# A change to a kernel

A Trainium2 kernel in Tile. Each change is traced through the code before it is run; then its result is given, and at the end why.

## The inputs

From the reference program:

~~~python
D_MODEL = 1024
BATCH = 1
SEQ = 512
DEPTH = 1
CHUNK = 64
S5_WIDTH = 512
S5_GROUP = 16
S5_GROUPS = S5_WIDTH // S5_GROUP
S5_STATE = 64
DT_MIN = 1e-3
DT_MAX = 1e-1
MLA_HEADS = 8
QK_NOPE = 64
QK_ROPE = 32
V_HEAD = 64
Q_LORA = 384
KV_LORA = 256
ROPE_THETA = 10000.0
Q_BLOCK = 128
SGU_WIDTH = 512
SGU_GROUPS = 4
SGU_CHUNK = 128
N_BRANCH = 3
BRANCH_WIDTH = 512
FF_HIDDEN = -(-8 * D_MODEL // (3 * 256)) * 256
DEEPNORM_ALPHA = (2 * DEPTH) ** 0.25
DEEPNORM_BETA = (8 * DEPTH) ** -0.25
LN_EPS = 1e-5
RMS_EPS = 1e-6
NEG_INF = -1e30
IN_WIDTHS = (S5_WIDTH, Q_LORA, KV_LORA, QK_ROPE, SGU_WIDTH, SGU_WIDTH, N_BRANCH * D_MODEL)
IN_OFFSETS = tuple(int(o) for o in np.cumsum(IN_WIDTHS)[:-1])
IN_WIDTH = sum(IN_WIDTHS)
kernel_name = 'hybrid_s5_mla_sgu_deepnorm_adaln'
_first_inputs = setup_inputs
_narrow_inputs = setup_inputs
~~~

The reference program's inputs, by name, type and shape:

~~~text
x: float32 [1, 512, 1024]
c: float32 [1, 1024]
w_ada: float32 [1, 1024, 6144]
b_ada: float32 [1, 6144]
w_in: float32 [1, 1024, 5280]
b_in: float32 [1, 5280]
s5_lambda_re: float32 [1, 32, 64]
s5_lambda_im: float32 [1, 32, 64]
s5_log_dt: float32 [1, 32]
s5_b_re: float32 [1, 32, 64, 16]
s5_b_im: float32 [1, 32, 64, 16]
s5_c_re: float32 [1, 32, 16, 64]
s5_c_im: float32 [1, 32, 16, 64]
s5_d: float32 [1, 512]
s5_w_glu: float32 [1, 512, 512]
s5_b_glu: float32 [1, 512]
mla_q_norm: float32 [1, 384]
mla_w_q_up: float32 [1, 384, 768]
mla_kv_norm: float32 [1, 256]
mla_w_kv_up: float32 [1, 256, 1024]
sgu_ln_g: float32 [1, 512]
sgu_ln_b: float32 [1, 512]
sgu_w_s: float32 [1, 4, 128, 128]
sgu_b_s: float32 [1, 4, 128]
w_branch: float32 [1, 3, 512, 1024]
w_out: float32 [1, 1024, 1024]
ln1_g: float32 [1, 1024]
ln1_b: float32 [1, 1024]
ffn_w_in: float32 [1, 1024, 5632]
ffn_w_out: float32 [1, 2816, 1024]
ln2_g: float32 [1, 1024]
ln2_b: float32 [1, 1024]
~~~

## The kernel

This version passes the check below. Parts that the changes do not touch are left out, as marked.

~~~python
import math
from contextlib import ExitStack
import numpy as np
import concourse.bass as bass
import concourse.tile as tile
from concourse import mybir
from concourse.masks import make_identity
from concourse._compat import with_exitstack
F32 = mybir.dt.float32
F32R = mybir.dt.float32r
I32 = mybir.dt.int32
AF = mybir.ActivationFunctionType
ALU = mybir.AluOpType
AX = mybir.AxisListType
PSUM = bass.MemoryType.PSUM
P = 128
N = 512
D = 1024
KD = 8
NT = 4
FF = 2816
KF = 22
HEADS = 8
ALPHA = 2.0 ** 0.25
SCALE = 96.0 ** -0.5
LN_EPS = 1e-5
RMS_EPS = 1e-6
NEG = -1e30
GELU_C = math.sqrt(2.0 / math.pi)
PAIRS = 16
CH = 128
PB = 4
INF = float("inf")
COLS = {}
# ... lines 35 to 40 left out
NCOL = _o
G0 = 7 * P
N4, N2 = 37, 9
LABELS = None
def ts(i, n=P):
    return slice(i * n, (i + 1) * n)
class Planner:
    class Engine:
        def __init__(self, plan, eng, name):
            self.plan, self.eng, self.name, self.free = plan, eng, name, 0.0
        def __getattr__(self, method):
            fn = getattr(self.eng, method)
            def call(*a, **kw):
                r = fn(*a, **kw)
                self.plan.issued(self, method, a, kw)
                if LABELS is not None:
                    import sys
                    fr = sys._getframe(1)
                    while fr.f_code.co_filename == __file__ and fr.f_code.co_name in (
                            "call", "run", "mm3", "hi_copy", "split", "fire", "rsqrt", "any_tt"):
                        fr = fr.f_back
                    LABELS[r.ins.name] = (fr.f_lineno, self.name, method)
                return r
            return call
    class Recorder:
        def __init__(self, plan):
            self.plan, self.ops = plan, []
            self.V, self.S, self.G, self.T, self.Y, self.X = (
                Planner.Rec(self, e) for e in (plan.V, plan.S, plan.G, plan.T, plan.Y, None))
        def drop(self, *tiles):
            self.ops.append((None, self.plan.drop, tiles, {}))
        def run(self, ahead=0.4):
            plan = self.plan
            ops, self.ops = self.ops, []
            for eng, method, a, kw in ops:
                if eng is None and not isinstance(method, str):
                    method(*a)
                    continue
                e = eng
                if e is None:
                    e = min((plan.V, plan.G), key=lambda q: max(q.free, plan.optime(method, a, kw)) + plan.cost(q, method, a, kw))
                yield lambda: max(plan.optime(method, a, kw) - (0.1 if e is plan.T else ahead), 0 if e is plan.T else e.free - 0.5)
                getattr(e, method)(*a, **kw)
    class Rec:
        def __init__(self, rec, eng):
            self.rec, self.eng = rec, eng
        def __getattr__(self, method):
            return lambda *a, **kw: self.rec.ops.append((self.eng, method, a, kw))
    class Pool:
        def __init__(self, tags, reserve):
            self.slots = [dict(tag=t, last=0.0, cls=None, name=None) for t in tags]
            self.reserve = reserve
        def room(self, cls):
            free = [s["last"] for s in self.slots if s["cls"] is None]
            kept = 0
            for c, n in self.reserve.items():
                if c != cls:
                    kept += max(0, n - sum(s["cls"] == c for s in self.slots))
            return min(free) if len(free) > kept else INF
    LAT = 0.12
    def __init__(self, nc, tc, sb, ps):
        self.nc, self.tc, self.sb, self.ps = nc, tc, sb, ps
        E = Planner.Engine
        self.V, self.S, self.G = E(self, nc.vector, "V"), E(self, nc.scalar, "S"), E(self, nc.gpsimd, "G")
        self.T, self.Y = E(self, nc.tensor, "T"), E(self, nc.sync, "Y")
        self.dma_free = 0.0
        self.ready, self.last, self.avail, self.owner = {}, {}, {}, {}
        self.tasks = []
        self.pools = {"s4": Planner.Pool([f"a{i}" for i in range(N4)], {"w": 9}),
                      "s2": Planner.Pool([f"c{i}" for i in range(N2)], {"m": 3}),
                      "ps": Planner.Pool([f"b{i}" for i in range(8)], {"m": 4})}
    def take(self, pool, cls, name, shape=None, dt=F32):
        p = self.pools[pool]
        s = min((s for s in p.slots if s["cls"] is None), key=lambda s: s["last"])
        s["cls"], s["name"] = cls, name
        if shape is None:
            shape = (P, 1024) if pool == "s4" else (P, 512)
        t = (self.ps if pool == "ps" else self.sb).tile(list(shape), dt, tag=s["tag"], name=name, bufs=1)
        self.avail[t.tensor.name] = s["last"]
        self.owner[t.tensor.name] = s
        return t
    def get(self, pool, cls, name, shape=None, dt=F32):
        yield lambda: self.pools[pool].room(cls)
        return self.take(pool, cls, name, shape, dt)
    def drop(self, *tiles):
        for t in tiles:
            s = self.owner[t.tensor.name]
            assert s["cls"] is not None
            s["cls"], s["name"] = None, None
    def keys(self, ap):
        n = ap.tensor.name
        if ap.space not in (bass.MemoryType.SB, PSUM):
            return [(n, 0)]
        dims = ap.ap
        off = ap.offset % dims[0][0] if dims[0][0] else ap.offset
        end = off + sum(s * (c - 1) for s, c in dims[1:])
        return [(n, i) for i in range(off // 512, end // 512 + 1)]
    @staticmethod
    def operands(a, kw):
        out = [kw["out"]] if "out" in kw else [a[0]]
        rest = list(a if "out" in kw else a[1:]) + [v for k, v in kw.items() if k not in ("out", "accum_out")]
        if kw.get("accum_out") is not None:
            out.append(kw["accum_out"])
        return out, [v for v in rest if isinstance(v, bass.AP)]
    def optime(self, method, a, kw):
        outs, ins = self.operands(a, kw)
        t = 0.0
        for ap in ins:
            for k in self.keys(ap):
                t = max(t, self.ready.get(k, 0.0))
        for ap in outs:
            t = max(t, self.avail.get(ap.tensor.name, 0.0))
            for k in self.keys(ap):
                t = max(t, self.last.get(k, 0.0))
        return t
# ... lines 156 to 177 left out
    def issued(self, e, method, a, kw):
        outs, ins = self.operands(a, kw)
        t = max(e.free, self.optime(method, a, kw))
        if e.name == "Y":
# ... lines 182 to 185 left out
            end = self.dma_free + 2.0
        else:
            end = e.free = t + self.cost(e, method, a, kw)
        lat = 0.0 if e.name == "T" else self.LAT
        for ap in ins:
            for k in self.keys(ap):
# ... lines 192 to 195 left out
        for ap in outs:
            for k in self.keys(ap):
                self.ready[k] = end + (0.0 if e.name == "T" and kw.get("stop") is False else max(lat, self.LAT))
                self.last[k] = max(self.last.get(k, 0.0), end)
            if ap.tensor.name in self.owner:
                s = self.owner[ap.tensor.name]
                s["last"] = max(s["last"], end)
    def when(self, *aps):
        return lambda: max([self.ready.get(k, 0.0) for ap in aps for k in self.keys(ap)] + [0.0])
    def spawn(self, gen, prio):
        t = dict(gen=gen, prio=prio, cond=lambda: 0.0, n=len(self.tasks))
        self.tasks.append(t)
        self.tasks.sort(key=lambda t: t["prio"])
    def run(self):
        while self.tasks:
            now = self.T.free
            best = None
            for t in self.tasks:
                c = t["cond"]()
                if c <= now:
                    best = t
                    break
                if best is None or c < best[0]:
                    best = (c, t)
            if isinstance(best, tuple):
                assert best[0] < INF, ("stuck", [(t["gen"].__name__, t["gen"].gi_frame.f_lineno) for t in self.tasks],
                                        {k: [s["name"] for s in p.slots] for k, p in self.pools.items()})
                self.T.free = max(self.T.free, best[0])
                best = best[1]
            try:
                best["cond"] = next(best["gen"]) or (lambda: 0.0)
            except StopIteration:
                self.tasks.remove(best)
class Event:
    def __init__(self):
        self.done = False
    def set(self):
        self.done = True
    def __call__(self):
        return 0.0 if self.done else INF
@with_exitstack
def hybrid_kernel(ctx: ExitStack, tc: tile.TileContext, a: dict, out: bass.AP, dbg=None):
    nc = tc.nc
    sb = ctx.enter_context(tc.tile_pool(name="sb", bufs=1))
    ps = ctx.enter_context(tc.tile_pool(name="ps", bufs=1, space=PSUM))
    dr = ctx.enter_context(tc.tile_pool(name="dr", bufs=1, space=bass.MemoryType.DRAM))
    ctx.enter_context(tc.manual_schedule())
    pl = Planner(nc, tc, sb, ps)
    V, S, G, T, Y = pl.V, pl.S, pl.G, pl.T, pl.Y
    get, take, drop, when, spawn = pl.get, pl.take, pl.drop, pl.when, pl.spawn
    HI, MID, LOW, MAIN, FILL = 0, 1, 2, 3, 4
    def fixed(name, shape, dt=F32):
        return sb.tile(list(shape), dt, tag=name, name=name, bufs=1)
    def small(name, shape, bufs=4):
        return sb.tile(list(shape), F32, tag=name, name=name, bufs=bufs)
    def f(ap):
        return ap.bitcast(F32)
    def dump(name, ap):
        if dbg is not None and name in dbg:
            Y.dma_start(dbg[name], ap)
    def hi_copy(o, i, eng=None):
        if eng is None:
            eng = min((S, G), key=lambda q: max(q.free, pl.optime("", (o, i), {})) + (0.0009 if q is S else 0.0011) * i.free_size())
        if eng is S:
            S.activation(o, i, AF.Copy)
        else:
            G.tensor_scalar(o, i, 1.0, 0.0, op0=ALU.mult, op1=ALU.add)
    def split(x, hi, lo, eng=None):
        hi_copy(hi, x, eng)
        V.tensor_tensor(lo, x, f(hi), op=ALU.subtract)
    def mm3(o, w, x, start, stop):
        T.matmul(o, w[0], x[0], start=start, stop=False)
        T.matmul(o, w[0], x[1], start=False, stop=False)
        T.matmul(o, w[1], x[0], start=False, stop=stop)
    def sl(w, s):
        return w[0][:, s], w[1][:, s]
    def pair(t):
        return t[:, 0], t[:, 1]
    class Load:
        def __init__(self, src, n):
            self.src, self.n, self.hi, self.lo, self.done = src, n, None, None, Event()
        def fetch(self, cls):
            self.raw = yield from get("s4", cls, "wr")
            Y.dma_start(self.raw[:, :self.n], self.src)
        def parts(self, cls, lo_eng=None):
            yield lambda: when(self.raw[:, :self.n])() - 0.3
            self.hi = yield from get("s4", cls, "wh", dt=F32R)
            self.lo = yield from get("s4", cls, "wl", dt=F32R)
            n = self.n
            hi_copy(self.hi[:, :n], self.raw[:, :n])
            (lo_eng or V).tensor_tensor(self.lo[:, :n], self.raw[:, :n], f(self.hi[:, :n]), op=ALU.subtract)
            drop(self.raw)
            self.done.set()
        def wait(self):
            yield self.done
            yield when(self.hi[:, :self.n], self.lo[:, :self.n])
            return self.hi, self.lo
        def free(self):
            drop(self.hi, self.lo)
    def load(src, n, cls="x", prio=None):
        w = Load(src, n)
        def task():
            yield from w.fetch(cls)
            yield from w.parts(cls)
        spawn(task(), HI if prio is None else prio)
        return w
    stream = []
    state = dict(fetched=0, split=0, used=0, raws=3, pairs=3)
    def streamer_fetch():
        for i, w in enumerate(stream):
            yield lambda: 0.0 if i - state["split"] < state["raws"] else INF
            yield from w.fetch("w")
    def streamer_split():
        for i, w in enumerate(stream):
            yield lambda: 0.0 if hasattr(w, "raw") and i - state["used"] < state["pairs"] else INF
            yield from w.parts("w")
            state["split"] = i + 1
    pos = [0]
    def next_w(src):
        w = stream[pos[0]]
        assert w.src is src, (pos[0],)
        pos[0] += 1
        yield from w.wait()
        return w
    def done_w(w):
        w.free()
        state["used"] += 1
    srcs = {}
    def src(name, *idx):
        if (name, idx) not in srcs:
            ap = a[name]
            for i in idx:
                ap = ap[i]
            srcs[name, idx] = ap
        return srcs[name, idx]
    def plan_w(name, *idx):
        stream.append(Load(src(name, *idx), 1024))
# ... lines 333 to 361 left out
    def col(n, i=0, k=1):
        return cols[:, COLS[n] + i:COLS[n] + i + k]
# ... lines 364 to 371 left out
    V.tensor_scalar(cact, cact, 0.5, None, op0=ALU.mult)
# ... lines 373 to 379 left out
    AB = fixed("AB", [P, 2, KD])
    du = dr.tile([4, P, 4, CH], F32, name="du")
    dy = dr.tile([4, P, 4, CH], F32, name="dy")
    def hk(k):
        return hT[0][:, k, :], hT[1][:, k, :]
    def htok(k, t):
        return hT[0][:, k, ts(t)], hT[1][:, k, ts(t)]
    def rsqrt(e, y, v, shape):
        t = small("rs_t", shape)
        e.tensor_scalar(y.bitcast(I32), v.bitcast(I32), -0.5, 1597463007.0, op0=ALU.mult, op1=ALU.add)
        for _ in range(3):
            e.scalar_tensor_tensor(t, v, -0.5, y, op0=ALU.mult, op1=ALU.mult)
            e.tensor_tensor(t, t, y, op=ALU.mult)
            e.scalar_tensor_tensor(y, t, 1.5, y, op0=ALU.add, op1=ALU.mult)
    def ada_fetch(ap):
        ws = []
        for i in range(2):
            w = yield from get("s4", "x", "ada", (P, 4, 256))
            Y.dma_start(w, ap[:, 4 * i:4 * i + 4, :])
            ws.append(w)
        return ws
    def ada_sum(e, acc, ws):
        e.tensor_scalar(acc, ws[0][:, 0, :], cact[:, 0:1], None, op0=ALU.mult)
        for k in range(1, KD):
            e.scalar_tensor_tensor(acc, ws[k // 4][:, k % 4, :], cact[:, k:k + 1], acc, op0=ALU.mult, op1=ALU.add)
    pg = []
    def startup():
# ... lines 407 to 409 left out
        pc = take("ps", "x", "pc", (P, 2 * KD))
        q, ready = [None] * KD, [Event() for _ in range(KD)]
        ws = [None] * KD
        came = [Event() for _ in range(KD)]
        h_done = [Event() for _ in range(KD)]
        def fetches():
            for k in range(KD):
                ada = yield from ada_fetch(a["w_ada1"][k])
                xk = yield from get("s2", "m", "xk")
                Y.dma_start(xk, a["xT"][k])
                w = Load(a["w_g0"][k], G0)
                yield from w.fetch("x")
                q[k] = (ada, xk, w)
                came[k].set()
        def modulation():
            r = pl.Recorder(pl)
            for k in range(KD):
                yield came[k]
                ada = q[k][0]
                acc = small("adaacc", [P, 256], 2)
                ada_sum(r.V, acc, ada)
                for s in range(2):
                    r.T.matmul(pc[:, 2 * k + s:2 * k + s + 1], acc[:, ts(s)], ones[:, 0:1], start=True, stop=True)
                r.V.tensor_scalar(mod1[:, k, 0:1], pc[:, 2 * k:2 * k + 1], col("sc1", k), 1.0, op0=ALU.add, op1=ALU.add)
                r.V.tensor_scalar(mod1[:, k, 1:2], pc[:, 2 * k + 1:2 * k + 2], col("sh1", k), None, op0=ALU.add)
                r.drop(*ada)
                yield from r.run()
                spawn(inputs_of(k), HI)
        def inputs_of(k):
            _, xk, w = q[k]
            r = pl.Recorder(pl)
            h32 = yield from get("s2", "m", "h32")
            r.S.activation(h32, xk, AF.Identity, scale=mod1[:, k, 0:1], bias=mod1[:, k, 1:2])
            r.S.activation(hT[0][:, k, :], h32, AF.Copy)
            r.V.tensor_tensor(hT[1][:, k, :], h32, f(hT[0][:, k, :]), op=ALU.subtract)
            r.drop(xk, h32)
            yield from r.run()
            h_done[k].set()
        def weights():
            r = pl.Recorder(pl)
            for k in range(KD):
                yield came[k]
                w = q[k][2]
                hi = yield from get("s4", "x", "wh", dt=F32R)
                lo = yield from get("s4", "x", "wl", dt=F32R)
                r.S.activation(hi[:, :G0], w.raw[:, :G0], AF.Copy)
                r.G.tensor_tensor(lo[:, :G0], w.raw[:, :G0], f(hi[:, :G0]), op=ALU.subtract)
                r.drop(w.raw)
                yield from r.run()
                ws[k] = (hi, lo)
                ready[k].set()
        spawn(fetches(), HI)
        spawn(modulation(), HI)
        spawn(weights(), HI)
        for k in range(KD):
            yield ready[k]
            hi, lo = ws[k]
            yield h_done[k]
            yield when(hi[:, :G0], lo[:, :G0], hT[1][:, k, :])
            for i in range(7):
                mm3(pg[i], (hi[:, ts(i)], lo[:, ts(i)]), hk(k), k == 0, k == KD - 1)
                yield None
            drop(hi, lo)
        drop(pc)
        pl.pools["s4"].reserve["w"] = 9
    L = {}
    kvn_done, cqn_done, k_done, v_done = Event(), Event(), Event(), Event()
    def rms(psums, bname, gname, nch, name):
        xs = []
        for c in range(nch):
# ... lines 480 to 487 left out
        for t in range(NT):
            for c in range(nch):
                r.T.matmul(ss[:, t:t + 1], xs[c][1][:, ts(t)], ones[:, 0:1], start=c == 0, stop=c == nch - 1)
        yield from r.run()
        drop(*(x[1] for x in xs))
        rr, v = small("rms_r", [P, NT]), small("rms_v", [P, NT])
# ... lines 494 to 497 left out
        for t in range(NT):
            r.T.matmul(rb[:, ts(t)], rr[:, t:t + 1].to_broadcast([P, P]), ident, start=True, stop=True)
        yield from r.run()
        res = []
        for c in range(nch):
# ... lines 503 to 508 left out
    def latents():
# ... lines 510 to 512 left out
        yield from rms(pg[0:2], "bckv", "kvn", 2, "kvn")
        kvn_done.set()
        kp = yield from get("s2", "x", "kp")
        ksh = yield from get("s2", "x", "ksh")
        V.tensor_scalar(kp, pg[5], col("bkpe"), None, op0=ALU.add)
        drop(pg[5])
        spawn(queries(), MID)
        V.stream_shuffle(ksh, kp, [(i + 16) % 32 for i in range(32)])
        G.tensor_tensor(kp, kp, rope[:, 0, :], op=ALU.mult)
        V.tensor_tensor(ksh, ksh, rope[:, 1, :], op=ALU.mult)
        V.tensor_tensor(kp, kp, ksh, op=ALU.add)
# ... lines 524 to 527 left out
        for hh in range(2):
            o = 64 * (1 - hh)
            G.memset(tab[64 * hh:64 * hh + 64, hh, :], 1.0)
            S.activation(tab[o:o + 32, hh, :], rope[o:o + 32, 0, :], AF.Copy)
            S.activation(tab[o + 32:o + 64, hh, :], rope[o + 32:o + 64, 1, :], AF.Copy)
        drop(rope)
        L["tab"] = tab
# ... lines 535 to 537 left out
        for p in range(4):
# ... lines 539 to 545 left out
            for e in range(2):
                r = slice(64 * e, 64 * e + 64)
                q = slice(64 - 64 * e, 128 - 64 * e)
                S.activation(prs[0][r, e, :], pk[r], AF.Copy)
                V.tensor_tensor(prs[1][r, e, :], pk[r], f(prs[0][r, e, :]), op=ALU.subtract)
                for i in range(2):
                    G.tensor_scalar(prs[i][q, e, :], f(krot[q, i, :]), 1.0, 0.0, op0=ALU.mult, op1=ALU.add)
            drop(pk)
            L["kh"].append(prs)
        drop(krot)
        wk.free()
        k_done.set()
        w = yield from wv.wait()
        L["vv"] = []
# ... lines 560 to 571 left out
    def queries():
        yield from rms(pg[2:5], "bcq", "qn", 3, "cqn")
        cqn_done.set()
# ... lines 575 to 639 left out
        def values(j):
            n = N - P * j
            pb = pt[j, "b"]
            yield when(pb[:, 0, :n], pb[:, 1, :n], vv[j])
            mm3(po[:, P * j:], (vv[j][:, 0, ts(h, 64)], vv[j][:, 1, ts(h, 64)]), (pb[:, 0, :n], pb[:, 1, :n]),
                j == 0, j == NT - 1)
            drop(pb)
# ... lines 647 to 677 left out
    def gelu2(e, x, o, sq):
        e.V.tensor_scalar(sq, sq, 0.044715, 1.0, op0=ALU.mult, op1=ALU.add)
        e.V.tensor_tensor(sq, sq, x, op=ALU.mult)
        e.S.activation(sq, sq, AF.Tanh, scale=GELU_C)
        e.V.scalar_tensor_tensor(o, sq, 1.0, x, op0=ALU.add, op1=ALU.mult)
    gu, ysgu, vs_t, ysgu_done = [], [], [], Event()
    def sgu_u(g, pu):
        x = gu[g // 2][:, g % 2, :]
        sq = yield from get("s2", "m", "uq")
        S.activation(x, pu, AF.Identity, bias=col("busgu", g))
        S.activation(sq, pu, AF.Square, bias=col("busgu", g))
        drop(pu)
        r = pl.Recorder(pl)
        gelu2(r, x, x, sq)
        r.drop(sq)
        yield from r.run()
# ... lines 694 to 763 left out
    PW = fixed("PW", [P, 2, 5, 16])
    lam = fixed("lam", [P, 48])
    S5 = {}
    u_done, s5_go, ys5_done = Event(), Event(), Event()
    def s5_params():
        Y.dma_start(lam, a["s5par"][:, 0:48])
        rec = pl.Recorder(pl)
        V = rec.V
        lre, lim, ldt = lam[:, 0:16], lam[:, 16:32], lam[:, 32:48]
        cnt = [0]
        def reg():
            cnt[0] += 1
            return prm[:, cnt[0] - 1, :]
        def rnd(o, x, scale):
            V.tensor_scalar(o, x, scale, 12582912.0, op0=ALU.mult, op1=ALU.add)
            V.tensor_scalar(o, o, -12582912.0, None, op0=ALU.add)
        tq, tr, tu, ti = reg(), reg(), reg(), reg()
        def horner(o, r, cs):
            V.tensor_scalar(o, r, cs[0], None, op0=ALU.mult)
            for c in cs[1:-1]:
                V.scalar_tensor_tensor(o, o, c, r, op0=ALU.add, op1=ALU.mult)
            V.tensor_scalar(o, o, cs[-1], None, op0=ALU.add)
        def pow2(x, n):
            V.tensor_scalar(ti.bitcast(I32), n, 127.0, 8388608.0, op0=ALU.add, op1=ALU.mult)
            V.tensor_tensor(x, x, ti, op=ALU.mult)
        def exp(o, x):
            V.tensor_scalar(o, x, -1000.0, 1000.0, op0=ALU.max, op1=ALU.min)
            rnd(tq, o, 1.0 / math.log(2.0))
            V.scalar_tensor_tensor(tr, tq, -0.693359375, o, op0=ALU.mult, op1=ALU.add)
            V.scalar_tensor_tensor(tr, tq, 2.12194440e-4, tr, op0=ALU.mult, op1=ALU.add)
            horner(o, tr, [1.0 / math.factorial(i) for i in range(8, -1, -1)])
            V.tensor_scalar(tu, tq, -126.0, 127.0, op0=ALU.max, op1=ALU.min)
            pow2(o, tu)
            V.tensor_tensor(tq, tq, tu, op=ALU.subtract)
            V.tensor_scalar(tu, tq, -126.0, 127.0, op0=ALU.max, op1=ALU.min)
            pow2(o, tu)
        dt, mag, th, cs, sn = reg(), reg(), reg(), reg(), reg()
        exp(dt, ldt)
        V.tensor_tensor(mag, lre, dt, op=ALU.mult)
        exp(mag, mag)
        V.tensor_tensor(th, lim, dt, op=ALU.mult)
# ... lines 805 to 809 left out
        V.tensor_tensor(r2, tr, tr, op=ALU.mult)
        horner(sp_, r2, [1.0 / 362880, -1.0 / 5040, 1.0 / 120, -1.0 / 6, 0.0])
        V.scalar_tensor_tensor(sp_, sp_, 1.0, tr, op0=ALU.add, op1=ALU.mult)
# ... lines 813 to 819 left out
        V.tensor_tensor(qs, qs, tq, op=ALU.mult)
        t1 = reg()
        def cmul(orr, oi, ar, ai, br, bi):
            V.tensor_tensor(t1, ai, bi, op=ALU.mult)
            V.tensor_tensor(orr, ar, br, op=ALU.mult)
            V.tensor_tensor(orr, orr, t1, op=ALU.subtract)
            V.tensor_tensor(t1, ai, br, op=ALU.mult)
            V.tensor_tensor(oi, ar, bi, op=ALU.mult)
            V.tensor_tensor(oi, oi, t1, op=ALU.add)
# ... lines 829 to 832 left out
        V.tensor_tensor(pw[1][0], mag, cs, op=ALU.mult)
        V.tensor_tensor(pw[1][1], mag, sn, op=ALU.mult)
# ... lines 835 to 838 left out
        V.tensor_tensor(m4, mag, mag, op=ALU.mult)
        V.tensor_tensor(m4, m4, m4, op=ALU.mult)
        am, den, fr, fi = reg(), reg(), reg(), reg()
        V.tensor_scalar(am, pw[1][0], -1.0, None, op0=ALU.add)
        V.tensor_tensor(den, lre, lre, op=ALU.mult)
        V.tensor_tensor(t1, lim, lim, op=ALU.mult)
        V.tensor_tensor(den, den, t1, op=ALU.add)
        V.reciprocal(den, den)
        V.tensor_tensor(fr, am, lre, op=ALU.mult)
        V.tensor_tensor(t1, pw[1][1], lim, op=ALU.mult)
        V.tensor_tensor(fr, fr, t1, op=ALU.add)
        V.tensor_tensor(fr, fr, den, op=ALU.mult)
        V.tensor_tensor(fi, pw[1][1], lre, op=ALU.mult)
        V.tensor_tensor(t1, am, lim, op=ALU.mult)
        V.tensor_tensor(fi, fi, t1, op=ALU.subtract)
        V.tensor_tensor(fi, fi, den, op=ALU.mult)
        u2r, u2i, u4r, u4i = reg(), reg(), reg(), reg()
        cmul(u2r, u2i, cs, sn, cs, sn)
        cmul(u4r, u4i, u2r, u2i, u2r, u2i)
        yield from rec.run()
        yield s5_go
        sp = yield from get("s4", "x", "sp")
        Y.dma_start(sp, a["s5par"][:, 48:])
        bre, bim, cre, cim = (sp[:, ts(i, 256)].rearrange("p (a c) -> p a c", c=16) for i in range(4))
        yield when(sp)
        def bc(x):
            return x.unsqueeze(2).to_broadcast([P, PAIRS, 16])
        tb = yield from get("s2", "x", "tb", (P, 2, PAIRS, 16))
        V.tensor_tensor(tb[:, 0], bim, bc(fi), op=ALU.mult)
        V.tensor_tensor(tb[:, 1], bre, bc(fi), op=ALU.mult)
        V.tensor_tensor(bre, bre, bc(fr), op=ALU.mult)
        V.tensor_tensor(bim, bim, bc(fr), op=ALU.mult)
        V.tensor_tensor(bre, bre, tb[:, 0], op=ALU.subtract)
        V.tensor_tensor(bim, bim, tb[:, 1], op=ALU.add)
        rec.drop(tb)
        crt = yield from get("s4", "x", "crt", (P, 2, PAIRS, 2, 16))
        rec.G.memset(crt, 0.0)
        for i, (s_, sg) in enumerate(((cre, 1.0), (cim, -1.0))):
            for g in range(2):
                r = slice(64 * g, 64 * g + 64)
                rec.G.tensor_scalar(crt[r, i, :, g, :], s_[r], sg, 0.0, op0=ALU.mult, op1=ALU.add)
        yield from rec.run()
        S5.update(bb=(bre, bim), cc=(cre, cim), crt=crt, m4=m4, sp=sp, rot=[])
        for b in range(2):
# ... lines 883 to 885 left out
            tm = yield from get("s2", "x", "rtm", (P, 8, 64))
            rec.G.memset(ct[:, :, 0:1], 1.0)
            rec.G.memset(st[:, :, 0:1], 0.0)
            V.tensor_copy(ct[:, :, 1], u4r[:, q])
            V.tensor_copy(st[:, :, 1], u4i[:, q])
            n = 2
            while n < CH:
                hc, hs = ct[:, :, n // 2:n // 2 + 1], st[:, :, n // 2:n // 2 + 1]
                V.tensor_tensor(tm[:, :, 0:1], hs, hs, op=ALU.mult)
                V.tensor_tensor(ct[:, :, n:n + 1], hc, hc, op=ALU.mult)
                V.tensor_tensor(ct[:, :, n:n + 1], ct[:, :, n:n + 1], tm[:, :, 0:1], op=ALU.subtract)
                V.tensor_tensor(tm[:, :, 0:1], hs, hc, op=ALU.mult)
                V.tensor_tensor(st[:, :, n:n + 1], tm[:, :, 0:1], tm[:, :, 0:1], op=ALU.add)
                w_ = n - 1
                ec = ct[:, :, n:n + 1].to_broadcast([P, 8, w_])
                es = st[:, :, n:n + 1].to_broadcast([P, 8, w_])
                lo_, hi_ = slice(1, n), slice(n + 1, 2 * n)
                V.tensor_tensor(tm[:, :, :w_], st[:, :, lo_], es, op=ALU.mult)
                V.tensor_tensor(ct[:, :, hi_], ct[:, :, lo_], ec, op=ALU.mult)
                V.tensor_tensor(ct[:, :, hi_], ct[:, :, hi_], tm[:, :, :w_], op=ALU.subtract)
                V.tensor_tensor(tm[:, :, :w_], ct[:, :, lo_], es, op=ALU.mult)
                V.tensor_tensor(st[:, :, hi_], st[:, :, lo_], ec, op=ALU.mult)
                V.tensor_tensor(st[:, :, hi_], st[:, :, hi_], tm[:, :, :w_], op=ALU.add)
                n *= 2
            rec.drop(tm)
            S5["rot"].append((ct, st))
            for i in range(2):
                spawn(s5_batch(2 * b + i), LOW)
            yield from rec.run()
    s5_turn = [Event() for _ in range(PAIRS // PB + 1)]
    s5_left = [PAIRS // PB]
    def s5_batch(b):
        if b > 0:
            yield s5_turn[b]
        M1 = CH - 1
        q = slice(b * PB, (b + 1) * PB)
        r = pl.Recorder(pl)
        def duo(name):
            o = yield from get("s4", "x", name, (P, 2, PB, P))
            return o
        def products(o, x, y, i0, part):
            w = yield from get("s2", "x", "wx", (P, 2, PB, 4, 16))
            for i, z in enumerate((x, y) if part == 0 else (y, x)):
                r.X.tensor_tensor(w[:, i], z[:, q, :].unsqueeze(2).to_broadcast([P, PB, 4, 16]),
                                  PW[:, i, i0:i0 + 4, q].rearrange("p j a -> p a j").unsqueeze(3).to_broadcast(
                                      [P, PB, 4, 16]), op=ALU.mult)
            r.G.memset(o, 0.0)
            for g in range(2):
                rg = slice(64 * g, 64 * g + 64)
                r.X.tensor_tensor(o.rearrange("p a (j g c) -> p a j g c", j=4, g=2)[rg, :, :, g, :], w[rg, 0], w[rg, 1],
                                  op=ALU.subtract if part == 0 else ALU.add)
            r.drop(w)
        wb = yield from duo("wb")
        wbt = yield from duo("wbt")
        for part in range(2):
            yield from products(wb[:, part], *S5["bb"], 0, part)
        yield from r.run()
        for part in range(2):
            pt = yield from get("ps", "x", "pwt", (P, PB, P))
            for j in range(PB):
                r.T.transpose(pt[:, j, :], wb[:, part, j, :], ident)
            r.S.activation(wbt[:, part], pt, AF.Copy)
            r.drop(pt)
            yield from r.run()
        pk = yield from get("ps", "x", "pkk", (P, PB, 32))
        for i in range(PB):
# ... lines 952 to 955 left out
        uw = yield from duo("utwt")
        ut, wt = uw[:, 0], uw[:, 1].rearrange("p a (i c) -> p a i c", i=4)
        r.G.memset(wt, 0.0)
        for i in range(4):
            for d in range(i + 1):
                r.S.activation(wt[32 * (3 - i + d):32 * (4 - i + d), :, i, :], pk[32 * d:32 * d + 32], AF.Copy)
        r.drop(pk)
        for j in range(4):
            r.Y.dma_start(ut[32 * (3 - j):32 * (4 - j)], du[b].rearrange("(g c) j k -> c g j k", g=4)[:, :, j, :])
        yield from r.run()
        wc = yield from duo("wc")
        for part in range(2):
            yield from products(wc[:, part], *S5["cc"], 1, part)
        yield from r.run()
        s5_turn[b + 1].set()
        ct, st = (t[:, PB * (b % 2):PB * (b % 2) + PB] for t in S5["rot"][b // 2])
        gi = yield from duo("gi")
        gr, gm = gi[:, 0], gi[:, 1]
        pr = yield from get("ps", "x", "psr", (P, 4, CH))
        for j in range(PB):
            r.T.matmul(pr[:, j, :], wbt[:, 0, j, :], ut[:, j, :], start=True, stop=True)
        yield from r.run()
        pi = yield from get("ps", "x", "psi", (P, 4, CH))
        for j in range(PB):
            r.T.matmul(pi[:, j, :], wbt[:, 1, j, :], ut[:, j, :], start=True, stop=True)
        r.drop(wbt)
        x1 = yield from get("s2", "x", "rx1", (P, 4, CH))
        x2 = yield from get("s2", "x", "rx2", (P, 4, CH))
        r.V.tensor_tensor(gr, pr, ct, op=ALU.mult)
        r.V.tensor_tensor(x2, pr, st, op=ALU.mult)
        r.drop(pr)
        r.V.tensor_tensor(x1, pi, st, op=ALU.mult)
        r.V.tensor_tensor(gm, pi, ct, op=ALU.mult)
        r.drop(pi)
        r.X.tensor_tensor(gr, gr, x1, op=ALU.add)
        r.X.tensor_tensor(gm, gm, x2, op=ALU.subtract)
        for t in (gr, gm):
            for i in range(PB):
# ... lines 994 to 998 left out
        r.X.tensor_tensor(gm, gm, ct, op=ALU.mult)
        r.X.tensor_tensor(gr, gr, x1, op=ALU.subtract)
        r.V.scalar_tensor_tensor(gm, gm, -1.0, x2, op0=ALU.mult, op1=ALU.subtract)
        r.drop(x1, x2)
        yield from r.run()
        py = yield from get("ps", "x", "py", (P, 4, CH))
        for k in range(PB):
# ... lines 1006 to 1009 left out
        ys = yield from get("s2", "x", "ys", (P, PB, CH))
        r.S.activation(ys, py, AF.Copy)
        r.drop(py)
        for i in range(4):
            r.Y.dma_start(dy[b].rearrange("(g c) i k -> c g i k", g=4)[:, :, i, :], ys[32 * i:32 * i + 32])
        r.drop(ys)
        yield from r.run()
        s5_left[0] -= 1
        if s5_left[0] == 0:
            drop(S5["sp"], S5["crt"], *(t for p_ in S5["rot"] for t in p_))
            spawn(s5_out(), MID)
    ys5 = []
    def s5_out():
# ... lines 1023 to 1025 left out
        for m in range(4):
# ... lines 1027 to 1034 left out
            r.drop(uT)
            r.S.activation(o[:, 0, :], z, AF.Copy)
            r.V.tensor_tensor(o[:, 1, :], z, f(o[:, 0, :]), op=ALU.subtract)
            r.drop(z)
            zs.append(o)
            yield from r.run(1.0)
        for m in range(4):
            w = yield from ws[m // 2].wait()
# ... lines 1043 to 1053 left out
            kj, jk = "p (k j) -> p j k", "p (j k) -> p j k"
            r.S.activation(o[:, 0, :].rearrange(kj, j=4), sg.rearrange(jk, j=4), AF.Copy, scale=0.25)
            r.V.scalar_tensor_tensor(o[:, 1, :].rearrange(kj, j=4), sg.rearrange(jk, j=4), 0.25,
                                     f(o[:, 0, :]).rearrange(kj, j=4), op0=ALU.mult, op1=ALU.subtract)
            r.drop(sg, z)
            yield from r.run(1.0)
            ys5.append(o)
        for w in ws:
            w.free()
        drop(*zs)
        for i in range(4):
            dump(f"ys5{i}", f(ys5[i]))
        ys5_done.set()
    gh = {}
    ada_done, g2_done = Event(), Event()
    def ada2():
        r = pl.Recorder(pl)
        for q in range(16):
            ws = yield from ada_fetch(a["w_ada2"][q])
            acc = small("adaacc", [P, 256], 2)
            ada_sum(r.V, acc, ws)
            r.drop(*ws)
            yield from r.run()
            if 4 <= q < 12:
                i, k = divmod(q - 4, 4)
                pc = yield from get("ps", "x", "pc2", (P, 2))
                for s in range(2):
                    r.T.matmul(pc[:, s:s + 1], acc[:, ts(s)], ones[:, 0:1], start=True, stop=True)
                r.V.tensor_tensor(cm2[:, i, 2 * k:2 * k + 2], pc, col("sh2" if i == 0 else "sc2", 2 * k, 2), op=ALU.add)
            else:
                i, k = (0, q) if q < 4 else (1, q - 12)
                if k == 0:
                    gh[i] = yield from get("s4", "x", "gh")
                pc = yield from get("ps", "x", "pc3", (P, 256))
                grow = small("grow", [1, 256], 1)
                Y.dma_start(grow, a["g_row"][:, i * D + 256 * k:i * D + 256 * (k + 1)])
                r.T.matmul(pc, ones, acc, start=True, stop=False)
                r.T.matmul(pc, ones[0:1, :], grow, start=False, stop=True)
                r.V.tensor_scalar(gh[i][:, ts(k, 256)], pc, 0.5, 0.5, op0=ALU.mult, op1=ALU.add)
            r.drop(pc)
            if q == 11:
                r.V.tensor_scalar(cm2[:, 1, :], cm2[:, 1, :], 1.0, None, op0=ALU.add)
                r.V.tensor_tensor(AB[:, 0, :], cm2[:, 1, :], col("l1g", 0, 8), op=ALU.mult)
                r.V.tensor_tensor(AB[:, 1, :], cm2[:, 1, :], col("l1b", 0, 8), op=ALU.mult)
                r.V.tensor_tensor(AB[:, 1, :], AB[:, 1, :], cm2[:, 0, :], op=ALU.add)
            yield from r.run()
            if q == 11:
                ada_done.set()
        g2_done.set()
    def tile_of(w, n, rhs, p, k0=0, start=True, stop=True):
        for k in range(n):
            mm3(p, sl(w, ts(k0 + k)), rhs[k], start and k == 0, stop and k == n - 1)
            yield None
    def resid(z, pz, g, x, hf, st):
        s = ts(hf, 512)
        r = take("s2", "m", "res")
        V.tensor_tensor(r, pz, g[:, s], op=ALU.mult)
        V.scalar_tensor_tensor(z[:, s], x[:, s], ALPHA, r, op0=ALU.mult, op1=ALU.add)
        drop(r)
        V.bn_stats(st[:, hf, :], z[:, s])
    def normalise(z, st):
        mv = small("mv1", [P, 2])
        V.bn_aggr(mv, st)
        rs, v2 = small("rstd", [P, 1]), small("vv2", [P, 1])
        V.tensor_scalar(v2, mv[:, 1:2], LN_EPS, None, op0=ALU.add)
        rsqrt(V, rs, v2, [P, 1])
        V.tensor_scalar(z, z, mv[:, 0:1], rs, op0=ALU.subtract, op1=ALU.mult)
    def main():
        yield from startup()
        H = [hk(k) for k in range(KD)]
        spawn(streamer_fetch(), HI)
        spawn(streamer_split(), HI)
        spawn(latents(), MID)
        for h in range(HEADS):
            spawn(head(h), MID)
        for m in range(4):
            if m == 0:
                pu = pg[6]
            else:
                w = yield from next_w(src("w_u5", m))
                pu = yield from get("ps", "m", "pu")
                yield from tile_of((w.hi, w.lo), KD, H, pu)
                done_w(w)
            uT = yield from get("s2", "m", "uT", (P, 4, CH))
            S.activation(uT, pu.rearrange("p (k j) -> p j k", j=4), AF.Identity, bias=col("bu5", m))
            drop(pu)
            Y.dma_start(du[m], uT)
            drop(uT)
        spawn(s5_params(), LOW)
        def gate(b, m, o):
            w = yield from next_w(src("w_gate", b * KD + m))
            pz = yield from get("ps", "m", "pz")
            yield from tile_of((w.hi, w.lo), KD, H, pz)
            done_w(w)
            S.activation(o, pz, AF.Tanh, bias=hbg[:, b * KD + m:b * KD + m + 1], scale=0.5)
            drop(pz)
        wbr = [None]
        def branch(b, m, y):
            if m % 2 == 0:
                wbr[0] = yield from next_w(src("w_br", b, m // 2))
            pp = yield from get("ps", "m", "pp")
            yield when(*y)
            yield from tile_of((wbr[0].hi, wbr[0].lo), 4, [pair(t) for t in y], pp, 4 * (m % 2))
            if m % 2 == 1:
                done_w(wbr[0])
            return pp
# ... lines 1160 to 1167 left out
        for g in range(4):
            w = yield from next_w(src("w_us", g))
            pu = yield from get("ps", "m", "pus")
            yield from tile_of((w.hi, w.lo), KD, H, pu)
            done_w(w)
            spawn(sgu_u(g, pu), MID)
        rows = []
        for i in range(2):
            t = yield from get("s4", "x", "rows", (P, 2, N))
            Y.dma_start(t, a["sgu_rows"][i:i + 1].to_broadcast([P, 2, N]))
            rows.append(t)
        pvs = []
        for t in range(NT):
            pvs.append((yield from get("ps", "m", "pvs")))
        for c in range(4):
            w = yield from next_w(src("w_vs", c))
            for k2 in range(2):
                k = 2 * c + k2
                for t in range(NT):
                    mm3(pvs[t], htok(k, t), sl((w.hi, w.lo), ts(k2, 512)), k == 0, k == KD - 1)
                    yield None
            done_w(w)
        spawn(sgu_v(pvs, rows), MID)
        spawn(ada2(), LOW)
        yield ymla_done
        s5_go.set()
        for m in range(KD):
            pp = yield from branch(1, m, ymla)
            V.scalar_tensor_tensor(acc[m], acc[m], 1.0, pp, op0=ALU.add, op1=ALU.mult)
            drop(pp)
        drop(*ymla)
        tz = []
        for i in range(4):
            tz.append((yield from get("s4", "x", "tz", (P, 2, N))))
        for m in range(KD):
            yield from gate(0, m, tz[m // 2][:, m % 2, :])
        for m in range(KD):
            tg = yield from get("s2", "m", "tg")
            yield from gate(2, m, tg)
# ... lines 1207 to 1241 left out
        def mtok(k, t):
            return mT[k][:, 0, ts(t)], mT[k][:, 1, ts(t)]
# ... lines 1244 to 1246 left out
        for c in range(4):
            w = yield from next_w(src("w_out", 0, c))
            for k2 in range(2):
                k = 2 * c + k2
                yield when(mT[k])
                for t in range(NT):
                    mm3(po[t], mtok(k, t), sl((w.hi, w.lo), ts(k2, 512)), k == 0, k == KD - 1)
                    yield None
            done_w(w)
# ... lines 1256 to 1262 left out
        for t in range(NT):
            pb = yield from get("ps", "m", "pob")
            for k in range(KD):
                if t == 0 and k % 2 == 0:
                    wo.append((yield from next_w(src("w_out", 1, k // 2))))
                w = wo[k // 2]
                mm3(pb, mtok(k, t), sl((w.hi, w.lo), ts(k % 2, 512)), k == 0, k == KD - 1)
                yield None
            spawn(norm1(t, xs[t], pb, st1[t], l1), MID)
        for w in wo:
            done_w(w)
# ... lines 1274 to 1278 left out
        for m in range(KF):
            ws = []
            pA = yield from get("ps", "m", "pfa")
            pB = yield from get("ps", "m", "pfb")
            halves = 2 if m < 2 else 1
            n = N // halves
            for i in range(2):
# ... lines 1286 to 1320 left out
        def gtok(k, t):
            return gT[k][:, 0, ts(t)], gT[k][:, 1, ts(t)]
# ... lines 1323 to 1344 left out
        KEEP = 4
# ... lines 1346 to 1399 left out
def layout(inputs):
# ... lines 1401 to 1403 left out
    A = {}
# ... lines 1405 to 1410 left out
    def acols(j, c0, n):
        return ada[:, :, j, c0:c0 + n].transpose(1, 0, 2)
# ... lines 1413 to 1416 left out
    vec = [i["c"], b_ada[0], b_ada[1], b_ada[2], b_ada[3], b_ada[4], b_ada[5], b_in[seg["u5"]], b_in[seg["cq"]],
           b_in[seg["ckv"]], np.tile(b_in[seg["kpe"]], 4), b_in[seg["us"]], b_in[seg["gate"]], i["s5_d"],
           i["s5_b_glu"], i["mla_q_norm"], i["mla_kv_norm"], i["ln1_g"], i["ln1_b"]]
    A["vec"] = cat(vec).reshape(NCOL, P).T
    def mtiles(w):
        k, m = w.shape
        return w.reshape(k // P, P, m // P, P).transpose(2, 1, 0, 3).reshape(m // P, P, k)
    g0 = cat([w_in[:, seg["ckv"]], w_in[:, seg["cq"]], np.tile(w_in[:, seg["kpe"]], (1, 4)), w_in[:, :P]], 1)
# ... lines 1425 to 1428 left out
    def ktiles(w):
        k = w.shape[0]
        return w.reshape(k // 256, 2, P, 512).transpose(0, 2, 1, 3).reshape(k // 256, P, 1024)
# ... lines 1432 to 1451 left out
    def st(v):
        return v.reshape((16, 2, 64) + v.shape[2:]).transpose((1, 2, 0) + tuple(range(3, v.ndim + 1))).reshape(
            (P, 16) + v.shape[2:])
# ... lines 1455 to 1461 left out
    A["rope"] = np.stack([np.tile(cat([cos, cos]), (4, 1)), np.tile(cat([-sin, sin]), (4, 1))], 1).astype(f32)
    return {k: np.ascontiguousarray(v, dtype=f32) for k, v in A.items()}
def kernel(**inputs):
    import concourse.bacc as bacc
    from concourse.bass_utils import run_bass_kernel_spmd
    A = layout(inputs)
    nc = bacc.Bacc("TRN2", target_bir_lowering=False, num_devices=1)
    arrays, aps = {}, {}
    for name, v in A.items():
        arrays["in_" + name] = v
        aps[name] = nc.dram_tensor("in_" + name, v.shape, F32, kind="ExternalInput").ap()
    o = nc.dram_tensor("out_0", (N, D), F32, kind="ExternalOutput").ap()
# ... lines 1474 to 1478 left out
~~~

## The check

Each version is built for the chip and then run in the instruction-level simulator with its race detector on. The run must end, and the outputs must be finite and agree with the reference within bounds. A version can fail by a data race, a semaphore race, a deadlock, NaN or inf, wrong values, a read of memory that it has not written, or a refusal by the build. The simulator fills memory that was never written with NaN and refuses most reads of bytes that still belong to an earlier tile. Tile gives a tile its slot at its first write; tiles of one tag take their slots in the order in which the code first writes them, while other ready work may be reordered; a deadlock over slots is found when the kernel is built.

## Change 1, to the kernel above

~~~diff
--- before.py
+++ after.py
@@ -277,13 +277,14 @@
         def fetch(self, cls):
             self.raw = yield from get("s4", cls, "wr")
             Y.dma_start(self.raw[:, :self.n], self.src)
-        def parts(self, cls, lo_eng=None):
+        def parts(self, cls):
             yield lambda: when(self.raw[:, :self.n])() - 0.3
             self.hi = yield from get("s4", cls, "wh", dt=F32R)
             self.lo = yield from get("s4", cls, "wl", dt=F32R)
             n = self.n
-            hi_copy(self.hi[:, :n], self.raw[:, :n])
-            (lo_eng or V).tensor_tensor(self.lo[:, :n], self.raw[:, :n], f(self.hi[:, :n]), op=ALU.subtract)
+            S.activation(self.hi[:, :n], self.raw[:, :n], AF.Copy)
+            e = G if G.free + 0.0023 * n < V.free + 0.0011 * n + 1.5 else V
+            e.tensor_tensor(self.lo[:, :n], self.raw[:, :n], f(self.hi[:, :n]), op=ALU.subtract)
             drop(self.raw)
             self.done.set()
         def wait(self):
@@ -461,6 +462,7 @@
         spawn(fetches(), HI)
         spawn(modulation(), HI)
         spawn(weights(), HI)
+        spawn(s5_params(), LOW)
         for k in range(KD):
             yield ready[k]
             hi, lo = ws[k]
@@ -855,7 +857,7 @@
         u2r, u2i, u4r, u4i = reg(), reg(), reg(), reg()
         cmul(u2r, u2i, cs, sn, cs, sn)
         cmul(u4r, u4i, u2r, u2i, u2r, u2i)
-        yield from rec.run()
+        yield from rec.run(0.0)
         yield s5_go
         sp = yield from get("s4", "x", "sp")
         Y.dma_start(sp, a["s5par"][:, 48:])
@@ -910,7 +912,7 @@
             rec.drop(tm)
             S5["rot"].append((ct, st))
             for i in range(2):
-                spawn(s5_batch(2 * b + i), LOW)
+                spawn(s5_batch(2 * b + i), MID)
             yield from rec.run()
     s5_turn = [Event() for _ in range(PAIRS // PB + 1)]
     s5_left = [PAIRS // PB]
@@ -1068,7 +1070,9 @@
     ada_done, g2_done = Event(), Event()
     def ada2():
         r = pl.Recorder(pl)
+        t0 = T.free
         for q in range(16):
+            yield lambda: 0.0 if T.free > t0 + 10.0 * q else t0 + 10.0 * q
             ws = yield from ada_fetch(a["w_ada2"][q])
             acc = small("adaacc", [P, 256], 2)
             ada_sum(r.V, acc, ws)
@@ -1124,6 +1128,7 @@
         spawn(streamer_fetch(), HI)
         spawn(streamer_split(), HI)
         spawn(latents(), MID)
+        spawn(ada2(), LOW)
         for h in range(HEADS):
             spawn(head(h), MID)
         for m in range(4):
@@ -1139,7 +1144,6 @@
             drop(pu)
             Y.dma_start(du[m], uT)
             drop(uT)
-        spawn(s5_params(), LOW)
         def gate(b, m, o):
             w = yield from next_w(src("w_gate", b * KD + m))
             pz = yield from get("ps", "m", "pz")
@@ -1188,7 +1192,6 @@
                     yield None
             done_w(w)
         spawn(sgu_v(pvs, rows), MID)
-        spawn(ada2(), LOW)
         yield ymla_done
         s5_go.set()
         for m in range(KD):
~~~

### Trace

1. The hunks, in order.
- `Load.parts`: `lo_eng` is removed; the hi copy always goes to `S`; the lo subtract goes to `G` or `V`. Touches the s4 tiles `wr` and `wh`, `wl` (the last two F32R).
- `startup`: `spawn(s5_params(), LOW)` is added. Touches `lam`, `prm`, `PW`.
- `s5_params`: `rec.run(0.0)` changes the `ahead` term of the issue condition.
- `s5_batch` is spawned at MID (1), no longer LOW (2). Touches `ct`, `st`, `du`, `dy`.
- `ada2`: a time gate `t0 + 10.0 * q` before each trip.
- `main`: `ada2` is spawned right after `latents`. Touches `adaacc` (2 slots), `gh`, `grow`, `cm2`, `AB`, PSUM `pc2`/`pc3`.
- The two old spawns are removed.

2. Operands in `parts`. `raw`, `hi` and `lo` are all s4 tiles in SBUF, so GpSimd meets no PSUM operand. `S` writes `hi[:, :n]`, then `e` reads `raw[:, :n]` and `f(hi[:, :n])`: the same n columns, 1024 for streamed weights. Tile records the read-after-write across engines. Is a GpSimd subtract into an F32R tile legal? The Trainium skill does not say; the identical form `r.G.tensor_tensor(lo[:, :G0], w.raw[:, :G0], f(hi[:, :G0]), ...)` in `weights` is built with the same dtypes and memories, and only the width differs. Both printed callers call `w.parts` with one argument, so dropping `lo_eng` breaks neither.

3. Early `s5_params`. Its first part reads `lam`, written by its own `Y.dma_start(lam, a["s5par"][:, 0:48])`, and registers of `prm` that it writes itself. The name is resolved when `startup` runs, which is inside `pl.run()` after all definitions. The allocation of `prm` is left out. The printed first part calls no `get`, so it holds no pool slot during startup. `run(0.0)` yields finite times only. It then stops at `yield s5_go`, and `s5_go.set()` follows the four `Y.dma_start(du[m], uT)` in `main`, so `du` is written before any batch reads it.

4. Early `ada2`. It reads `cact` and `ones`, written before `startup`. It is spawned after `startup` returns, so all eight `adaacc` tiles of `modulation` are traced first and the tag order holds. The gate returns 0.0 or `t0 + 10q`: t0 at q=0, t0+80 at q=8, t0+150 at q=15, always finite, and `Planner.run` advances `T.free` to the smallest condition. `q` is evaluated while the generator is parked in that trip. `gh[0]` is taken at q=0 and `gh[1]` at q=12, each filled in four 256-column pieces, 1024 in all. Readers come later in the trace than before relative to these writes. The cost is two s4 slots held longer plus two `ada` slots in passing, out of 37 with 9 reserved. A shortage would trip the "stuck" assert; the total cannot be formed from the printed lines. PSUM class "x" needs more than 4 free banks when no "m" bank is held, and `pc` is dropped each trip.

5. The priority change. In `s5_params`, the writes of `ct` and `st` are only recorded: `rec.G.memset(ct[:, :, 0:1], 1.0)` and all `V.` lines, with `V = rec.V`. The loop runs n = 2, 4, …, 64, six trips of 11 ops, plus 4 before: 70 ops. They are issued by `yield from rec.run()`, after `spawn(s5_batch(...))`. Trace order decides the dependencies: a read of `ct` traced before a later write sees the bytes as they were. What keeps `r.V.tensor_tensor(gr, pr, ct, ...)` behind the 70 writes? No Event does. In the passing version both tasks are LOW, the sort is stable, and `s5_params` stands earlier, so it wins whenever both are ready. At MID the batch is scanned first.

6. The b=0 table against batch 0. `s5_params` still runs whenever its condition is at or below `now` and no HI or MID task's is. Each of its table ops on V is due at `max(optime - 0.4, V.free - 0.5)`. Batch 0 must first issue two `products` (each 2 broadcast multiplies, a memset, 2 combines), 8 transposes, the `pkk` matmuls, 10 copies on `S`, 4 DMAs with a 2.0 latency, two more `products` and 8 matmuls. Batch ops on `S`, `G`, `T` and DMA leave V to the table chain. The chain is mostly tiny: the widest ops are 8×63 elements, six of them. Each dependent op adds `LAT` 0.12 plus its cost. `cost` is left out, so the two durations cannot be computed. The count suggests they are of the same order, roughly 70 short V ops against about 45 ops with cross-engine waits, so the question stays open.

7. What batch 0 would meet. It reads `ct[:, 0:4]`, all 128 columns. The last trip, n=64, writes column 64 and columns 65..127. If the read is traced before those writes, it covers bytes of a slot that still belong to an earlier tile, and the simulator refuses it. `main` (priority 3) keeps the clock moving with matmuls, and the scan favours LOW over MAIN, so the chain is served at every tick where V is within 0.5 of `now`. After `ymla_done` the heads are finished, and V's other load includes weight splits, now partly moved to `G`, and eight gate products. That favours the chain.

8. The b=1 table. `S5["rot"].append` for b=1 precedes the spawn of batches 2 and 3, so the index exists. Batch 2 waits on `s5_turn[2]`, set by batch 1 after its `wc` products. The b=1 chain starts only once the b=0 chain ends and its `get` calls succeed; lines 883 to 885 are left out. It then competes for V with batches 0 and 1, whose scans and rotations now go first. Batch 2 cannot start before it is spawned, so it again has its full prologue to cover, now with V busier and the chain yielding to three MID tasks. Batch 2's own `X` ops also queue on V or G. A further hazard is slots: batch 1 at MID may take `wb`, `wbt`, `uw`, `wc`, `gi` before the b=1 tables get theirs, but batches 0 and 1 finish without the b=1 tables and release them, so no cycle forms.

9. Weighing. Steps 2 to 4 close mostly on printed lines; the slot total stays open. The riskiest access is `r.V.tensor_tensor(gr, pr, ct, ...)` in batch 2 against the n=64 writes of the b=1 table. The nearest closing line is `yield lambda: max(plan.optime(...) - ..., e.free - 0.5)`, which lets the chain issue in every gap while the batch waits on transposes, copies and DMAs; it is an ordering by modelled time, not a guarantee. The plan is deterministic, so it either holds or fails at one point. If it fails, the first fault would be a read of another tile's bytes; a stuck plan ranks second. The printed lines show no certain fault, and a pass is forecast with real doubt.

Verdict before the run: it passes the check (chance of passing: 57 in 100).

### Result

The version read memory that it had not written, or went out of bounds.

~~~text
RuntimeError: Attempt to read data for sbuf tensor rot_3222 (id: 488) accessed memory that's potentially conflicting with
  - gu_1605 (line 118, id: 266)
~~~

## Trying a fix

Step 7 found this fault: `rot_3222` (id 488) is the table read too early, and `gu_1605` (line 118, id 266) the slot's earlier tile. MID in `spawn(s5_batch(2 * b + i), MID)` set it off. The repair must order reads after all table writes; an Event keeps the prologue's overlap.

~~~diff
--- before.py
+++ after.py
@@ -915,4 +915,6 @@
                 spawn(s5_batch(2 * b + i), MID)
             yield from rec.run()
+            s5_rot[b].set()
+    s5_rot = [Event() for _ in range(2)]
     s5_turn = [Event() for _ in range(PAIRS // PB + 1)]
     s5_left = [PAIRS // PB]
@@ -970,4 +972,5 @@
             yield from products(wc[:, part], *S5["cc"], 1, part)
         yield from r.run()
+        yield s5_rot[b // 2]
         s5_turn[b + 1].set()
         ct, st = (t[:, PB * (b % 2):PB * (b % 2) + PB] for t in S5["rot"][b // 2])
~~~

Each `s5_rot[b]` is set after `rec.run()` has issued the whole table, and both of its batches wait before reading it. The table task already holds `ct`, `st` and `tm`, so it can finish while a batch waits. Waiting before `s5_turn[b + 1].set()` also limits how many prologues hold slots. The remaining risk is the s4 total under early `ada2`, or a fault the first one hid. Chance of passing: 77 in 100.

The patched version passed the check.

The run confirms that no table bytes are read before they are written; it was not run on a chip. The fault is cured, with more order than needed: "keeps the prologue's overlap" holds only for the waiting batch. Since `yield s5_rot[b // 2]` precedes `s5_turn[b + 1].set()`, batch 1's prologue waits for the b=0 table and batch 3's for b=1. A wait after that `set()` would spare them. That `ct` and `st` are held rests on left-out lines. No run changes the priority alone, so that MID "set it off" is inferred; the run bears out the missing order itself.

## Why change 1 failed

`Planner.run` scans tasks sorted by `prio` and takes the first whose condition is due, and dependencies follow traced order. With both tasks at LOW, the stable sort kept `s5_params` first; that precedence, not an Event, likely protected the passing kernel. A chip would be harmed too (not run): the read is ordered before the missing writes, so stale data enters `gr` and `gm`.

The trace in hindsight. Step 5 asked the deciding question and answered it: "No Event does." Step 9 then forecast a pass on what it called "an ordering by modelled time, not a guarantee". Step 7 assumed "the chain is served at every tick where V is within 0.5 of `now`"; `run` breaks at the first due task, so HI and MID tasks, batches included, go ahead of the chain. Step 6 undercounts the batch: four `products` of 5 ops, 8 transposes, 2 copies, a memset, 10 copies, 4 DMAs and 8 matmuls make 53 plus the `pkk` matmuls, not "about 45". The 70 table ops recount correctly, two being GpSimd memsets; but 24 of them write the scratch `tm`, so step 5's "70 writes" are 46 writes of `ct` and `st`. Against 70 largely chained ops at lower priority with no Event, the likelier outcome was a read of bytes not yet written, though `cost` is left out and the printed lines cannot settle it. The message does not show whether batch 2, step 9's riskiest case, was the reader. The stuck plan ranked second did not occur; the patched version adds no slot and passes.

To carry over. When a change raises a consumer task's priority above the task that spawns it before issuing its own recorded writes, look for an Event between the last write and the first read, or for a spawn placed after the last write. With neither, the read may be traced early, and modelled timing is no guarantee. A change that only shifts the modelled times calls for the same look.
